# A change to a kernel

A Trainium2 kernel in Tile. Each change is traced through the code before it is run; then its result is given, and at the end why.

## The inputs

From the reference program:

~~~python
D_MODEL = 1024
BATCH = 1
SEQ = 256
DEPTH = 1
GRID_W = 64
CTX_LEN = 256
N_HEADS_M = 4
HEAD_DIM_M = 128
W_M = N_HEADS_M * HEAD_DIM_M
N_HEADS_H = 4
HEAD_DIM_H = 128
W_H = N_HEADS_H * HEAD_DIM_H
CONV_K = 3
CHUNK_M = 64
CHUNK_H = 32
N_EXPERTS = 32
TOP_K = 4
D_EXPERT = D_MODEL
SWIGLU_LIMIT = 7.0
SWIGLU_ALPHA = 1.702
MOE_BLOCK = 256
EPS = 1e-6
SPLIT_SIZES = (2 * W_M, W_M, W_M, W_H, W_H, W_H, 2 * W_H, D_MODEL, D_MODEL, 4 * N_HEADS_M)
SPLIT_POINTS = tuple(np.cumsum(SPLIT_SIZES)[:-1].tolist())
N_IN = int(sum(SPLIT_SIZES))
kernel_name = 'hybrid_mlstm_hgrn2_moe_dit'
_drawn_inputs = setup_inputs
def setup_inputs(seed: int = 0) -> dict:
    key = jax.random.key(seed)
    ks = jax.random.split(key, 32)
    nrm = jax.random.normal
    D, F, E, H = D_MODEL, D_EXPERT, N_EXPERTS, N_HEADS_M
    i_bias = 0.1 * nrm(ks[10], (DEPTH, 2, H))
    f_bias = 3.0 + 3.0 * jax.random.uniform(ks[11], (DEPTH, 2, H))
    b_in = jnp.concatenate([0.02 * nrm(ks[12], (DEPTH, N_IN - 4 * H)),
                            jnp.concatenate([i_bias, f_bias], axis=1).reshape(DEPTH, 4 * H)], axis=-1)
    return {
        'x': nrm(ks[0], (BATCH, SEQ, D)),
        'c': nrm(ks[1], (BATCH, D)),
        'ctx': nrm(ks[2], (BATCH, CTX_LEN, D)),
        'c_ctx': nrm(ks[3], (D,)),
        'w_ada': 0.5 * D ** -0.5 * nrm(ks[4], (DEPTH, D, 6 * D)),
        'b_ada': 0.02 * nrm(ks[5], (DEPTH, 6 * D)),
        'norm_mix_pre': 1.0 + 0.05 * nrm(ks[6], (DEPTH, D)),
        'norm_mix_post': 1.0 + 0.05 * nrm(ks[7], (DEPTH, D)),
        'norm_ffn_pre': 1.0 + 0.05 * nrm(ks[8], (DEPTH, D)),
        'norm_ffn_post': 1.0 + 0.05 * nrm(ks[9], (DEPTH, D)),
        'w_in': D ** -0.5 * nrm(ks[13], (DEPTH, D, N_IN)),
        'b_in': b_in,
        'conv_w': (CONV_K * CONV_K) ** -0.5 * nrm(ks[14], (DEPTH, CONV_K, CONV_K, 2 * W_M)),
        'lb_raw': 0.1 * nrm(ks[15], (DEPTH + 1, 2, W_H)),
        'm_norm': 1.0 + 0.05 * nrm(ks[16], (DEPTH, W_M)),
        'h_norm': 1.0 + 0.05 * nrm(ks[17], (DEPTH, W_H)),
        'w_pa': W_M ** -0.5 * nrm(ks[18], (DEPTH, W_M, D)),
        'w_pb': W_H ** -0.5 * nrm(ks[19], (DEPTH, W_H, D)),
        'w_out': D ** -0.5 * nrm(ks[20], (DEPTH, D, D)),
        'w_router': D ** -0.5 * nrm(ks[21], (DEPTH, D, E)),
        'b_router': 0.01 * nrm(ks[22], (DEPTH, E)),
        'w_gu': D ** -0.5 * nrm(ks[23], (DEPTH, E, D, 2 * F)),
        'b_gu': 0.02 * nrm(ks[24], (DEPTH, E, 2 * F)),
        'w_dn': F ** -0.5 * nrm(ks[25], (DEPTH, E, F, D)),
        'b_dn': 0.02 * nrm(ks[26], (DEPTH, E, D)),
    }
def setup_inputs(seed=0):
    import zlib
    import numpy as np
    out = dict(_drawn_inputs(seed))
    spreads = {}
    factors = {'norm_ffn_post': 3.786, 'lb_raw': 8.0, 'b_router': 4.083, 'b_gu': 8.0, 'b_dn': 8.0}
    for name, (base, spread) in spreads.items():
        noise = np.random.default_rng([zlib.crc32(name.encode()), seed]).standard_normal(out[name].shape)
        drawn = base * np.exp(spread * noise) if base else spread * noise
        out[name] = __import__('jax').numpy.asarray(drawn.astype(out[name].dtype))
    for name, factor in factors.items():
        out[name] = (out[name] * factor).astype(out[name].dtype)
    return out
~~~

## The kernel

This version passes the check below. Parts that the changes do not touch are left out, as marked.

~~~python
from contextlib import ExitStack
import concourse.bass as bass
import concourse.tile as tile
from concourse import mybir
from concourse._compat import with_exitstack
F32 = mybir.dt.float32
F32R = mybir.dt.float32r
BF = mybir.dt.bfloat16
I32 = mybir.dt.int32
U32 = mybir.dt.uint32
AF = mybir.ActivationFunctionType
OP = mybir.AluOpType
AX = mybir.AxisListType
PSUM = bass.MemoryType.PSUM
P = 128
D = 1024
KB = 8
T = 256
NTOK = 512
# ... lines 20 to 27 left out
MQ, MK, MV, MO = 0, 512, 1024, 1536
HQ, HI, HG, HF = 2048, 2560, 3072, 3584
# ... lines 30 to 54 left out
def layer_kernel(ctx: ExitStack, tc, x, c, ctxt, c_ctx, w_ada, b_ada, n_mix_pre, n_mix_post, n_ffn_pre,
                 n_ffn_post, w_in, b_in, conv_w, lb_raw, m_norm, h_norm, w_pa, w_pb, w_out, w_router,
# ... lines 57 to 59 left out
    w_ada, b_ada, w_in, b_in, conv_w = w_ada[0], b_ada[0], w_in[0], b_in[0], conv_w[0]
# ... lines 61 to 65 left out
    def pool(name, space=None, stack=ctx):
        kw = {} if space is None else {"space": space}
        return stack.enter_context(tc.tile_pool(name=name, bufs=1, reuse_waits="tile", **kw))
# ... lines 69 to 72 left out
    ident = cp.tile([P, P], F32, name="ident")
# ... lines 74 to 85 left out
    nwt = [cp.tile([P, w], F32, name=f"nwt{i}") for i, w in enumerate((1,) * 12 + (16,) * 2 + (2,) * 4)]
# ... lines 87 to 90 left out
    B_ADA, N_PRE, B_IN, N_FFN = 0, 48, 56, 108
    CONV, LB, MN, HN = 0, 72, 88, 92
    g2n = keep.tile([P, D], F32, name="g2n")
    xr = keep.tile([P, 4 * D], F32, name="xr")
    x1, h2 = (xr[:, i * 2 * D:(i + 1) * 2 * D].rearrange("p (c d) -> p c d", c=2) for i in range(2))
    hmh = keep.tile([P, 4 * 512], F32, name="hmh")
    h_m, h_h = (hmh[:, i * D:(i + 1) * D].rearrange("p (c f) -> p c f", c=2) for i in range(2))
# ... lines 98 to 100 left out
    psm = pst.enter_context(tc.tile_pool(name="psm", bufs=1, space=PSUM, side="right", reuse_waits="tile"))
# ... lines 102 to 109 left out
    cols = fs.tile([P, 116], F32, name="cols")
    cols2 = fs.tile([P, 96], F32, name="cols2")
    xl = fx.tile([P, KB, NTOK], F32R, name="xl")
    xh = fxh.tile([P, KB, NTOK], F32R, name="xh", tag="c8")
    fps = ExitStack()
    fp = pool("fp", stack=fps)
    qT = fp.tile([P, HM, T], F32, name="qT")
    kT = fp.tile([P, HM, NTOK], F32, name="kT")
    img = [fp.tile([P, 6, 66], F32, name=f"img{i}") for i in range(2)]
    cim = fp.tile([P, 258], F32, name="cim")
    msk = fp.tile([P, NCONST - C_CM], F32, name="msk")
    cmask = msk[:, 0:256].rearrange("p (d t) -> p d t", d=2)
    lmask = msk[:, 256:].rearrange("p (n t) -> p n t", t=32)
    mgb = fp.tile([P, 2], F32, name="mgb")
    wmg = fp.tile([P, KB, 16], F32, name="wmg")
    bvi = fp.tile([P, 2, 512], F32, name="bvi")
    shc = fp.tile([P, 2, KB], F32, name="shc")
    scc = fp.tile([P, 2, KB], F32, name="scc")
    lb = fp.tile([P, 8], F32, name="lb")
    olb = fp.tile([P, 8], F32, name="olb")
    nb = fp.tile([P, 8], F32, name="nb")
# ... lines 131 to 136 stand in the diff
    sp = pool("sp", stack=st)
    rows = sp.tile([P, P], F32, name="rows")
    rowc = bgu[0:16, 0:P]
# ... lines 140 to 155 stand in the diff
    nc.gpsimd.dma_start(rows[108:116], n_ffn_pre[0].rearrange("(a b) -> a b", b=P))
    nc.gpsimd.dma_start(rows2[0:72], conv_w.rearrange("i j (a b) -> (i j a) b", b=P))
    nc.gpsimd.dma_start(rows2[72:88], lb_raw.rearrange("l d (a b) -> (l d a) b", b=P))
    nc.gpsimd.dma_start(rows2[88:92], m_norm[0].rearrange("(a b) -> a b", b=P))
    nc.gpsimd.dma_start(rows2[92:96], h_norm[0].rearrange("(a b) -> a b", b=P))
    for t_ in (mgb, ada_sb, cs):
        nc.vector.memset(t_, 0.0)
    for i in range(2):
        nc.gpsimd.memset(img[i], 0.0)
    nc.gpsimd.memset(cim, 0.0)
    def ada_load(c0, k):
        w = raw_tile()
        nc.sync.dma_start(w, w_ada[k * P:(k + 1) * P, c0:c0 + 2048])
        return w
    def ada_mm(bank, w, k):
        for j in range(4):
            nc.tensor.matmul(bank[32 * j:32 * j + 32, :], cs[:, k, :], w[:, 512 * j:512 * j + 512],
                             start=(k == 0), stop=(k == KB - 1), skip_group_check=True)
    def mm_bank():
        return pmm.tile([P, 512], F32, name="mm", tag="mm", bufs=3)
    def half(w_, k0, nk, c0, n):
        def load():
            w = raw_tile()
            nc.sync.dma_start(w.rearrange("p (k f) -> p k f", f=n),
                              w_[k0 * P:(k0 + nk) * P, c0:c0 + n].rearrange("(k p) f -> p k f", p=P))
            return w
        return load
    n_split = [0]
    def split_tiles():
        n_split[0] += 1
        return [(ring0, ring1)[n_split[0] % 2].tile([P, 2048], F32R, name="wp", tag=t) for t in ("wh", "wl")]
    def split(w, eng):
        hi, lo = split_tiles()
        nc.scalar.copy(hi, w)
        eng.tensor_tensor(lo, w, hi.bitcast(F32), op=OP.subtract)
        return hi, lo
    def mm3(o, ls, rs, late):
        n = len(ls)
        for i, (a, b) in enumerate(((0, 0), (0, 1), (1, 0)) if late == 0 else ((0, 0), (1, 0), (0, 1))):
            for k in range(n):
                nc.tensor.matmul(o, ls[k][a], rs[k][b], start=(i + k == 0), stop=(i == 2 and k == n - 1))
    tc_ = psm.tile([P, 16], F32, name="tc_", tag="tr", bufs=1)
    nc.tensor.transpose(tc_, rowc, ident[0:16, 0:16])
    nc.vector.tensor_copy(csig[:, 1], tc_)
    nc.scalar.activation(csig[:, 0], csig[:, 1], AF.Sigmoid)
    nc.vector.tensor_mul(cs[:, :, 0:2], csig[:, 1].rearrange("p (r k) -> p k r", k=KB),
                         csig[:, 0].rearrange("p (r k) -> p k r", k=KB))
    def columns():
        tcol = psm.tile([P, 116], F32, name="tcol", tag="tr", bufs=1)
# ... lines 205 to 214 stand in the diff
    def rstd_begin(dst, src, n):
        w = dst.shape[-1]
        a, t = (nwt.pop()[:, 0:w] for _ in range(2))
        nc.vector.tensor_scalar(a, src, -0.5 / n, -0.5 * EPS, op0=OP.mult, op1=OP.add)
        nc.scalar.activation(dst, src, AF.Ln, bias=eps, scale=1.0 / n)
        ex = nc.scalar.activation(dst, dst, AF.Exp, scale=-0.5)
        def finish():
            nc.vector.tensor_mul(t, dst, dst)
            nc.vector.tensor_mul(t, t, a)
            nc.vector.scalar_tensor_tensor(dst, t, 1.5, dst, op0=OP.add, op1=OP.mult)
            return ex
        return finish
    def rstd_of(dst, src, n):
        return rstd_begin(dst, src, n)()
    tps = []
# ... lines 230 to 238 left out
    def normalised(toks, r, junk):
        sl = ss[:, 2 * r:2 * r + 2]
        sq = [nc.scalar.activation(junk, toks[:, i], AF.Square, accum_out=sl[:, i:i + 1]) for i in range(2)]
        with exp_table(sq):
            ex = rstd_of(sl, sl, D)
        for i in range(2):
            nc.vector.tensor_scalar(toks[:, i], toks[:, i], sl[:, i:i + 1], None, op0=OP.mult)
        return ex
    def tokens_T(toks):
        for i in range(2):
            for g in range(2):
                tp = psm.tile([P, 4, P], F32, name="tp", tag="A", bufs=2)
                for k in range(4):
                    tps.append(nc.tensor.transpose(tp[:, k], toks[:, i, (4 * g + k) * P:(4 * g + k + 1) * P], ident))
                dst = xs[:, 4 * g:4 * g + 4, i * P:(i + 1) * P]
                if g == 0:
# ... lines 255 to 285 stand in the diff
    hexp = []
    estack = []
    def step(n=1):
        for _ in range(n):
            while work:
                try:
                    next(work[0])
                    break
                except StopIteration:
                    work.pop(0)
    def blocks_T(n, *evac, late=0):
        def run(hi, lo):
            h3, l3 = (a.rearrange("p (k f) -> p k f", k=KB) for a in (hi, lo))
            for j, ev in enumerate(evac):
                def blk(j=j, ev=ev):
                    b = mm_bank()
                    cs_ = slice(j * P, (j + 1) * P)
                    mm3(b[:, 0:n], [(h3[:, k, cs_], l3[:, k, cs_]) for k in range(KB)],
                        [(xh[:, k, 0:n], xl[:, k, 0:n]) for k in range(KB)], late)
                    ev(b)
                yield blk
        return run
    def blocks_N(ev):
        def run(hi, lo):
            h3, l3 = (a.rearrange("p (k f) -> p k f", k=KB) for a in (hi, lo))
            for i in range(2):
                def blk(i=i):
                    b = mm_bank()
                    for c2 in range(2):
                        ts_ = slice((2 * i + c2) * P, (2 * i + c2 + 1) * P)
                        mm3(b[:, c2 * 256:(c2 + 1) * 256], [(xh[:, k, ts_], xl[:, k, ts_]) for k in range(KB)],
# ... lines 317 to 330 left out
    hq_ = hg2.enter_context(tc.tile_pool(name="hq_", bufs=1, side="right", reuse_waits="tile"))
# ... lines 332 to 343 left out
    def ev_hq(j):
        def ev(b):
            sg = hq_.tile([P, T], F32, name="sg", tag="sg", bufs=2)
            with after([cex]):
                sig.append(nc.scalar.activation(sg, b[:, 0:T], AF.Sigmoid, bias=bi(HQ + j * P)))
            nc.vector.scalar_tensor_tensor(hqT[:, j], b[:, 0:T], bi(HQ + j * P), sg, op0=OP.add, op1=OP.mult)
        return ev
    def ev_hf(r):
        def ev(b):
            if r % 4 < 2:
                sig.append(nc.scalar.activation(lf[r], b, AF.Sigmoid, bias=bi(HF + r * P)))
                sig.append(nc.scalar.activation(kk[r], b, AF.Sigmoid, bias=nb[:, r:r + 1], scale=-1.0))
# ... lines 356 to 358 left out
    def ev_hi(cc):
        def ev(b, i):
            nc.vector.tensor_add(hi_sb[:, 2 * i:2 * i + 2, cc * 256:(cc + 1) * 256], b.rearrange("p (c f) -> p c f", c=2),
                                 bvi[:, 1:2, cc * 256:(cc + 1) * 256].to_broadcast([P, 2, 256]))
# ... lines 363 to 366 left out
    def last_heads():
        sg2 = []
        with after(hexp):
            for r in (2, 6, 3, 7):
                sg2.append(nc.scalar.activation(kk[r], lf[r], AF.Sigmoid, scale=-1.0))
                sg2.append(nc.scalar.activation(lf[r], lf[r], AF.Sigmoid))
        estack.append(exp_table(sg2))
# ... lines 374 to 376 left out
    def hgrn_head(h):
        q = hqT[:, h]
        rl = (h, 4 + h)
        A = hq_.tile([P, 2, T], F32, name="A", tag="A_", bufs=1)
        nc.vector.tensor_tensor_scan(A[:, 0], scm[0], lf[rl[0]][:, 0:T], 0.0, OP.mult, OP.add)
        nc.vector.tensor_tensor_scan(A[:, 1, ::-1], scm[1][:, ::-1], lf[rl[1]][:, 0:T][:, ::-1], 0.0, OP.mult, OP.add)
# ... lines 383 to 386 left out
        nc.vector.tensor_tensor_scan(G[:, 0, 0:T - 1][:, ::-1], one, lf[rl[0]][:, T + 1:NTOK][:, ::-1], 0.0, OP.mult, OP.add)
        nc.vector.tensor_tensor_scan(G[:, 1, 1:T], one, lf[rl[1]][:, T:NTOK - 1], 0.0, OP.mult, OP.add)
        hexp.append(nc.scalar.activation(G, G, AF.Exp))
        for d in range(2):
            nc.gpsimd.tensor_tensor(G[:, d], G[:, d], kk[rl[d]][:, T:NTOK], op=OP.mult)
        X = xr[:, 0:14 * T].rearrange("p (d l t) -> p d l t", d=2, t=T)
        Y = hq_.tile([P, 2, 4, P], F32, name="Y", tag="Y", bufs=1)
        q2 = q.rearrange("p (c t) -> p c t", c=2)
        ks = hq_.tile([P, T], F32, name="ks", tag="ks", bufs=1)
        nc.gpsimd.tensor_tensor(ks, kk[rl[0]][:, 0:T], kk[rl[1]][:, 0:T], op=OP.add)
        yield
        for d in range(2):
            qh, kh = (1, 0) if d == 0 else (0, 1)
            for li, B in enumerate(LEVELS):
                a4 = A[:, d].rearrange("p (n u b) -> p n u b", u=2, b=B)
                x4 = X[:, d, li].rearrange("p (n u b) -> p n u b", u=2, b=B)
                n = T // (2 * B)
                ref = a4[:, :, 0, B - 1:B] if d == 0 else a4[:, :, 1, 0:1]
                ref = ref.to_broadcast([P, n, B])
                nc.vector.tensor_sub(x4[:, :, qh], a4[:, :, qh], ref)
                nc.vector.tensor_sub(x4[:, :, kh], ref, a4[:, :, kh])
            hexp.append(nc.scalar.activation(X[:, d], X[:, d], AF.Exp))
# ... lines 409 to 411 left out
            hexp.append(nc.scalar.activation(Y[:, d, 0:2], A[:, d].rearrange("p (c t) -> p c t", c=2), AF.Exp))
            hexp.append(nc.scalar.activation(Y[:, d, 2], A[:, d, last * P:(last + 1) * P], AF.Exp, bias=end))
            hexp.append(nc.scalar.activation(Y[:, d, 3], A[:, d, first * P:(first + 1) * P], AF.Exp, scale=-1.0, bias=end))
# ... lines 415 to 418 left out
        for d in range(2):
            qh, kh = (1, 0) if d == 0 else (0, 1)
            kc = kk[rl[d]][:, 0:T]
            for li, B in enumerate(LEVELS):
                x4 = X[:, d, li].rearrange("p (n u b) -> p n u b", u=2, b=B)
# ... lines 424 to 428 left out
        tr = psm.tile([P, 2, 2, P], F32, name="trh", tag="tr", bufs=1)
        for d in range(2):
            for ch in range(2):
                nc.tensor.transpose(tr[:, d, ch], G[:, d, ch * P:(ch + 1) * P], ident)
        kt = hq_.tile([P, 2, 2, P], F32, name="kt", tag="kt", bufs=1)
        nc.scalar.activation(kt, tr, AF.Identity)
        hs = slice(h * P, (h + 1) * P)
        yield
        so = psm.tile([P, 2, P], F32, name="so", tag="O", bufs=1)
# ... lines 438 to 444 left out
        for ch in range(2):
            blk = pts[:, 3 * ch]
            xl_ = lambda d, li, a, n: X[:, d, li, ch * P + a:ch * P + a + n]
# ... lines 448 to 457 left out
        for ch in range(2):
            db = psm.tile([P, NTERM, 32], F32, name="db", tag="A", bufs=2)
            for tm in range(NTERM):
                for j in range(4):
                    a = ch * P + 32 * j
                    if tm < NTERM - 1:
                        l_ = r_ = X[:, tm % 2, 2 + tm // 2, a:a + 32]
                    else:
                        l_, r_ = ks[:, a:a + 32], q[:, a:a + 32]
# ... lines 467 to 470 left out
            nc.vector.tensor_reduce(ds_, dm.rearrange("p n t -> p t n"), AX.X, OP.add)
            for j in range(4):
                sl = slice(32 * j, 32 * j + 32)
                nc.vector.tensor_copy(pt[sl, 3 * ch, sl], ds_[sl])
        yield
        for ch in range(2):
            o = psm.tile([P, P], F32, name="ho_", tag="O", bufs=1)
# ... lines 478 to 482 left out
    def ev_conv(blk, with_ctx):
        wcol = lambda t: cols2[:, CONV + 8 * t + blk:CONV + 8 * t + blk + 1]
        def ev(b):
            im = img[blk % 2]
            nc.scalar.activation(im[:, 1:5, 1:65], b[:, 0:T].rearrange("p (r w) -> p r w", w=64), AF.Identity,
                                 bias=bi(blk * P))
            y = kT[:, blk - 4] if with_ctx else qT[:, blk]
            y3 = y[:, 0:T].rearrange("p (r w) -> p r w", w=64)
            for t in range(9):
                src = im[:, t // 3:t // 3 + 4, t % 3:t % 3 + 64]
                if t == 0:
                    nc.vector.tensor_scalar(y3, src, wcol(t), None, op0=OP.mult)
                else:
                    nc.vector.scalar_tensor_tensor(y3, src, wcol(t), y3, op0=OP.mult, op1=OP.add)
            if with_ctx:
                nc.scalar.activation(cim[:, 1:257], b[:, T:NTOK], AF.Identity, bias=bi(blk * P))
                for t in range(3):
                    src = cim[:, t:t + T]
                    if t == 0:
                        nc.vector.tensor_scalar(y[:, T:NTOK], src, wcol(3 + t), None, op0=OP.mult)
                    else:
                        nc.vector.scalar_tensor_tensor(y[:, T:NTOK], src, wcol(3 + t), y[:, T:NTOK], op0=OP.mult,
                                                       op1=OP.add)
        return ev
    R36 = 36
    M = {}
    def mlstm_pool():
# ... lines 510 to 512 left out
        M["one"] = one1[0:R36].to_broadcast([R36, NTOK])
        for n in ("gi", "gf", "ga", "gb"):
            M[n] = mp.tile([R36, NTOK], F32, name=n + "_", tag=n + "_")
        M["gcol"] = mp.tile([P, 8, R36], F32, name="gcol")
    def gates():
# ... lines 518 to 520 left out
        b = mm_bank()
# ... lines 522 to 530 left out
        mm3(b, [(wz[:, k], wzl[:, k]) for k in range(KB)], [(xh[:, k], xl[:, k]) for k in range(KB)], 0)
        swap = lambda a: a.rearrange("p (h t) -> p h t", h=2)[:, ::-1, :]
        halves = lambda a: a.rearrange("p (h t) -> p h t", h=2)
        for dst, base, col in ((gi, 0, 0), (gf, 64, 1)):
            nc.scalar.activation(halves(dst[0:4]), swap(b[base:base + 4, :]), AF.Identity)
            nc.scalar.activation(dst[32:36], b[base + 32:base + 36, :], AF.Identity)
            nc.vector.tensor_scalar(dst, dst, mgb[0:R36, col:col + 1], None, op0=OP.add)
# ... lines 538 to 541 left out
        nc.vector.scalar_tensor_tensor(gf, gf, 0.0, ga_, op0=OP.min, op1=OP.subtract)
        nc.vector.tensor_tensor_scan(gb_[0:4], cone[0:4], gf[0:4], 0.0, OP.mult, OP.add)
        nc.vector.tensor_tensor_scan(gb_[32:36, ::-1], cone[32:36], gf[32:36, ::-1], 0.0, OP.mult, OP.add)
# ... lines 545 to 548 left out
        nc.vector.scalar_tensor_tensor(gb_, gb_, -1.0, ga_, op0=OP.mult, op1=OP.subtract)
        nc.vector.tensor_scalar(ga_, ga_, -1.0, None, op0=OP.mult)
        yield
        tg = psm.tile([P, 8, R36], F32, name="tg", tag="tr", bufs=1)
        for i, src in enumerate((gi, gb_)):
            for ch in range(4):
                nc.tensor.transpose(tg[:, 4 * i + ch], src[:, ch * P:(ch + 1) * P], ident[0:R36, 0:R36])
        nc.scalar.activation(gcol[:, 0:4], tg[:, 0:4], AF.Identity)
        nc.scalar.activation(gcol[:, 4:8], tg[:, 4:8], AF.Exp)
    def silu_qk():
        sg = hq_.tile([P, 2, NTOK], F32, name="csg", tag="Y")
        n_ = 0
        for h in range(HM):
            for a, n, sc in ((qT[:, h], T, float(P) ** -0.5), (kT[:, h], NTOK, None)):
                g = sg[:, n_ % 2, 0:n]
                n_ += 1
                sig.append(nc.scalar.activation(g, a, AF.Sigmoid))
# ... lines 566 to 569 left out
    def ev_v(cc):
        def ev(b, i):
            bv = bvi[:, 0:1, cc * 256:(cc + 1) * 256].rearrange("p o (h d) -> p o h d", d=P)
            for c2 in range(2):
                nc.vector.tensor_add(v_sb[:, 2 * i + c2, 2 * cc:2 * cc + 2, 0:P],
# ... lines 575 to 582 left out
    def mlstm_head(h):
        mp, ga_ = M["mp"], M["ga"]
        sA = psm.tile([P, 2, T], F32, name="sA", tag="A", bufs=2)
        sB = psm.tile([P, 2, T], F32, name="sB", tag="A", bufs=2)
# ... lines 587 to 590 left out
        mb = psm.tile([P, 2, T], F32, name="mb", tag="tr", bufs=1)
        for d in range(2):
            lat = slice(T, NTOK) if d == 0 else slice(0, T)
            r = 32 * d + h
            nc.tensor.matmul(mb[:, d], ident[0:R36, r:r + 1].to_broadcast([R36, P]), ga_[:, lat], start=True, stop=True)
# ... lines 596 to 598 left out
        for d in range(2):
            nc.vector.tensor_tensor(nx[:, d, 0:3:2], nm[:, d].rearrange("p (c t) -> p c t", c=2),
                                    cmask[:, d:d + 1].to_broadcast([P, 2, P]), op=OP.add)
            nc.vector.tensor_copy(nx[:, d, 1], nm[:, d, (1 - d) * P:(2 - d) * P])
        yield
        W = []
        for d in range(2):
            wt = mp.tile([P, 7, P], F32, name="wt", tag=f"wt{d}", bufs=1)
            for ch in range(2):
                exps.append(nc.scalar.activation(wt[:, 2 * ch:2 * ch + 2], nm[:, d].rearrange("p (c t) -> p c t", c=2),
                                                 AF.Exp, bias=g_col(d, 0, True, ch, h)))
            lo, hi = ((4, 6), (6, 7)) if d == 0 else ((4, 5), (5, 7))
            for ch, (a, z) in enumerate((lo, hi)):
                exps.append(nc.scalar.activation(wt[:, a:z], nx[:, d, a - 4:z - 4], AF.Exp, bias=g_col(d, 0, False, ch, h)))
# ... lines 613 to 620 left out
            W.append(wt)
        yield
        for tch in range(2):
            o = psm.tile([P, 2, P + 1], F32, name="mo_", tag="O", bufs=1)
            for d in range(2):
# ... lines 626 to 631 left out
                for n, (blk, vch) in enumerate(terms):
# ... lines 633 to 642 left out
            nc.vector.scalar_tensor_tensor(dst, o[:, 1, 0:P], dn2[:, 1:2], dst, op0=OP.mult, op1=OP.add)
# ... lines 644 to 646 left out
    def late_pool():
        hg2.close()
        L["stack"] = ExitStack()
        lp = L["pool"] = L["stack"].enter_context(tc.tile_pool(name="late", bufs=1, side="right", reuse_waits="tile"))
# ... lines 651 to 653 left out
        L["ga"], L["gb"] = (xr[:, i * 2 * D:(i + 1) * 2 * D].rearrange("p (k t) -> p k t", t=T) for i in range(2))
        L["g1n"] = lp.tile([P, D], F32, name="g1n")
        L["hj"] = ada_sb[:, 0]
    def ada_rest():
# ... lines 658 to 660 left out
        for hf in range(2):
            b = mm_bank()
            for k in range(KB):
                ada_mm(b, ada_load(2048 + 2048 * hf, k), k)
                step(1)
            nc.vector.tensor_add(ada_sb[:, hf], ada_sb[:, hf], b)
    def router_columns():
        t = psm.tile([P, 4, P], F32, name="s2t", tag="tr", bufs=1)
        ji = lambda a: a.rearrange("p (j i) -> p j i", j=2)
        for hf, rows_, dst in ((0, slice(64, 128, 32), s2c), (1, slice(0, 64, 32), a2c)):
            for i in range(4):
                nc.tensor.transpose(t[:, i], ada_sb[:, hf, i * P:(i + 1) * P], ident)
            nc.vector.tensor_copy(ji(dst), t[:, :, rows_].rearrange("p i j -> p j i"))
        nc.vector.scalar_tensor_tensor(a2c, a2c, 1.0, cols[:, N_FFN:N_FFN + KB], op0=OP.add, op1=OP.mult)
        b = psm.tile([P, E], F32, name="sbp", tag="tr", bufs=1)
        for k in range(KB):
            nc.tensor.matmul(b, s2c[:, k:k + 1].to_broadcast([P, P]), wr_sb[:, k], start=(k == 0), stop=(k == KB - 1))
        nc.vector.tensor_add(br_sb, br_sb, b)
        nc.vector.tensor_tensor(wr_sb, wr_sb, a2c[:, :, None].to_broadcast([P, KB, E]), op=OP.mult)
    def ada_rows():
        router_columns()
        dr = tc.dram_tile([8, 512], F32, name="dr")
        for hf in range(2):
            nc.sync.dma_start(dr[4 * hf:4 * hf + 4, :], ada_sb[0:P:32, hf])
        for i, dst, vec in ((0, L["g1n"], n_mix_post[0]), (3, g2n, n_ffn_post[0])):
            nc.sync.dma_start(dst, bass.AP(tensor=dr.tensor, offset=dr.offset + 1024 * i, ap=[[0, P], [1, D]]))
            nrm = M["mp"].tile([P, D], F32, name="nrm", tag="wt1")
            nc.sync.dma_start(nrm, bcast_rows(vec, D))
            nc.vector.tensor_mul(dst, dst, nrm)
    def ev_gate(n, c0, blk):
        def ev(b):
            nc.scalar.activation(L[n][:, blk], b[:, 0:T], AF.Identity, bias=bi(c0 + blk * P))
        return ev
# ... lines 694 to 705 stand in the diff
    mv_ = [(win(MV + 256 * cc), blocks_N(ev_v(cc))) for cc in range(2)]
    def to_hgrn():
        silu_qk()
        estack.append(exp_table(sig))
        for r in (0, 4, 1, 5):
            log_f(r)
    def first_heads():
        work.extend(hgrn_head(h) for h in (0, 1))
    def to_last():
        step(100)
        last_heads()
    def to_mlstm():
        step(100)
# ... lines 719 to 727 stand in the diff
    unit(*hf_[2])
    unit(*hf_[3], None, ada_rest)
    unit(*mv_[0], to_last)
    unit(*mv_[1])
    def to_late():
        to_mlstm()
        step(100)
        work.extend(mlstm_head(h) for h in range(HM))
        late_pool()
        ada_rows()
    def head_norms():
        step(100)
        gmo, ghg, gga = (L[n] for n in ("mo", "hg", "ga"))
        hss, hj = yss, L["hj"]
# ... lines 742 to 749 left out
        with after(exps[-8:] + [ex]):
            sg3.append(nc.scalar.activation(gmo, gmo, AF.Sigmoid))
            for j in range(HM):
                sg = hj[:, (j % 2) * T:(j % 2) * T + T]
                sg3.append(nc.scalar.activation(sg, ghg[:, j], AF.Sigmoid))
                nc.gpsimd.tensor_tensor(ghg[:, j], ghg[:, j], sg, op=OP.mult)
            for j in range(2):
                sg3.append(nc.scalar.activation(gga[:, 4 * j:4 * j + 4], gga[:, 4 * j:4 * j + 4], AF.Sigmoid))
        for i, (src, gate, nrm) in enumerate(((h_m, gmo, MN), (h_h, ghg, HN))):
            for h in range(HM):
                tr = psm.tile([P, 2, P], F32, name="tra", tag="A", bufs=2)
                for ch in range(2):
                    sl = src[:, ch, h * P:(h + 1) * P]
                    nc.vector.tensor_scalar(sl, sl, hss[:, 8 * i + 4 * ch + h:8 * i + 4 * ch + h + 1], None, op0=OP.mult)
                    nc.tensor.transpose(tr[:, ch], sl, ident)
                nc.vector.scalar_tensor_tensor(gate[:, h], tr.rearrange("p c t -> p (c t)"),
                                               cols2[:, nrm + h:nrm + h + 1], gate[:, h], op0=OP.mult, op1=OP.mult)
                hi, lo = L["aT"][:, 0, i], L["aT"][:, 1, i]
                nc.scalar.copy(hi[:, h], gate[:, h])
# ... lines 769 to 771 left out
    for c0, n, cnt_ in ((HG, "hg", 2), (MO, "mo", 2), (GA, "ga", 4), (GB, "gb", 4)):
        for cc in range(cnt_):
            unit(win(c0 + 256 * cc), blocks_T(T, ev_gate(n, c0, 2 * cc), ev_gate(n, c0, 2 * cc + 1)),
                 to_late if first else head_norms if (n, cc) == ("gb", 2) else None)
# ... lines 776 to 780 left out
    ctmp = xr[:, 0:3 * D].rearrange("p (c d) -> p c d", c=3)
    nc.sync.dma_start(ctmp[:, 0:2], ctxt.rearrange("(t p) d -> p t d", p=P))
    cex = normalised(ctmp[:, 0:2], 1, ctmp[:, 2])
    def small_loads():
        nc.sync.dma_start(msk, consts[:, C_CM:NCONST])
        nc.sync.dma_start(bvi[:, 0], bcast_rows(b_in[MV:MV + 512], 512))
        nc.sync.dma_start(bvi[:, 1], bcast_rows(b_in[HI:HI + 512], 512))
        nc.sync.dma_start(wmg, w_in[:, MG:MG + 16].rearrange("(k p) f -> p k f", p=P))
        for g, (col, pp) in enumerate(((0, 0), (0, 32), (1, 0), (1, 32))):
            nc.sync.dma_start(mgb[pp:pp + 4, col:col + 1],
                              b_in[MG + 4 * g:MG + 4 * g + 4].rearrange("(a b) -> a b", b=1))
        tmp = hq_.tile([P, 352], F32, name="tmp", tag="Y")
        nc.sync.dma_start(tmp, consts[:, 0:352])
        nc.vector.tensor_copy(tri, tmp[:, C_TRI:C_TRI + P])
        nc.vector.tensor_copy(idb, tmp[:, C_ID:C_ID + P])
        nc.vector.tensor_copy(iot, tmp[:, C_IOT:C_IOT + CAP])
        nc.vector.tensor_copy(ecol, tmp[:, C_ROW:C_ROW + E])
# ... lines 798 to 803 stand in the diff
        with after([cex] if i == 0 else []):
            nxt = prep(units[i + 1]) if i + 1 < len(units) else None
        for blk in u[1](*cur):
            blk()
            step(2 if work and len(work) <= 2 else 1)
        if u[3]:
            u[3]()
        if i == 0:
            with after(sig[-1:] + tps[-1:]):
                bounds()
        if i == 2:
            small_loads()
        cur = nxt
    step(100)
    show("h_m", hmh[:, 0:D])
    show("h_h", hmh[:, D:2 * D])
# ... lines 820 to 828 left out
    hb0, hb2 = (rl.tile([P, 2, D], BF, name=n) for n in ("hb0", "hb2"))
# ... lines 830 to 849 left out
    merges = [half(w_pa, 0, HM, 0, 512), half(w_pb, 0, HM, 0, 512), half(w_pa, 0, HM, 512, 512),
              half(w_pb, 0, HM, 512, 512)]
    mraw = [merges[0]()]
    gu_first = [load_gu(0, i) for i in range(2)]
    mraw.append(merges[1]())
    t, load_c2 = load_gu(0, 2, False)
    gu_first.append(t)
    load_c2(0)
    wout = [half(w_out, 0, KB, 256 * i, 256) for i in range(4)]
# ... lines 859 to 863 left out
    yh, yl = (xl.rearrange("p k t -> p (k t)")[:, i * 2 * D:(i + 1) * 2 * D].rearrange("p (k t) -> p k t", t=T)
              for i in range(2))
    wo = [None] * 4
    def split_out(q_, hl_, eng, w):
        nc.scalar.copy(hl_[0], w)
        eng.tensor_tensor(hl_[1], w, hl_[0].bitcast(F32), op=OP.subtract)
        wo[q_] = [a.rearrange("p (k f) -> p k f", k=KB) for a in hl_]
# ... lines 871 to 873 left out
    gu_first.append(t)
    def parts_of(blks):
        for blk in blks:
            nc.scalar.copy(yh[:, blk], gga[:, blk])
        for blk in blks:
            low_part(blk)
    for n_ in range(4):
# ... lines 881 to 883 left out
        else:
            split_out(0, split_tiles(), nc.vector, w0)
# ... lines 886 to 902 left out
        blks = [slice(4 * q_ + 2 * j2, 4 * q_ + 2 * j2 + 2) for j2 in range(2)]
        for j2, blk in enumerate(blks):
            b = mm_bank()
            for j in range(2):
                cs_ = slice((2 * j2 + j) * P, (2 * j2 + j + 1) * P)
                mm3(b[:, j * T:(j + 1) * T], [(wh_[:, k, cs_], wl_[:, k, cs_]) for k in range(HM)],
# ... lines 909 to 914 left out
    split_out(1, split_tiles(), nc.vector, w1)
# ... lines 916 to 918 left out
    split_out(3, split_tiles(), nc.gpsimd, hmh)
    halves_ = [slice(512 * hf, 512 * hf + 512) for hf in range(2)]
# ... lines 921 to 925 left out
    toks_ = [slice(ch * P, (ch + 1) * P) for ch in range(2)]
    banks_ = {}
    def terms(ch, q_, part, ks):
        b = banks_.setdefault((ch, q_ // 2), None)
        if b is None:
            b = banks_[ch, q_ // 2] = mm_bank()
        l, r = ((0, 0), (1, 0), (0, 1))[part]
        for k in ks:
            nc.tensor.matmul(b[:, (q_ % 2) * 256:(q_ % 2) * 256 + 256], (yh, yl)[l][:, k, toks_[ch]], wo[q_][r][:, k],
                             start=(part == 0 and k == 0), stop=(part == 2 and k == KB - 1), skip_group_check=True)
# ... lines 936 to 941 left out
    def first_norm(ch):
        r1 = yss[:, ch:ch + 1]
        nc.vector.tensor_add(r1, ys2[:, ch, 0:1], ys2[:, ch, 1:2])
        return rstd_begin(r1, r1, D)
    def residual(ch, hf):
        hs_, r1 = halves_[hf], yss[:, ch:ch + 1]
        nc.vector.scalar_tensor_tensor(x1[:, ch, hs_], ybuf[:, ch, hs_], r1, x1[:, ch, hs_], op0=OP.mult, op1=OP.add)
    def second_norm(ch):
        r2 = yss[:, 2 + ch:3 + ch]
        nc.vector.tensor_add(r2, xs2[:, ch, 0:1], xs2[:, ch, 1:2])
        return rstd_begin(r2, r2, D)
# ... lines 953 to 994 left out
    def turned(ch, g):
        tr = psm.tile([P, 4, P], F32, name="trr", tag="A", bufs=2)
        for k in range(4):
            nc.tensor.transpose(tr[:, k], x1[:, ch, (4 * g + k) * P:(4 * g + k + 1) * P], ident)
        return tr
    def logits(ch):
        lT = psm.tile([P, P], F32, name="lT", tag="O", bufs=1)
        for g in range(2):
            for k in range(4):
                nc.tensor.matmul(lT[32 * k:32 * k + 32], wr_sb[:, 4 * g + k], xT[ch][g][:, k], start=(g == 0),
                                 stop=(g == 1), skip_group_check=True)
        return lT
    def logits_back(ch, lT):
        l_sb = trT[:, ch * P:(ch + 1) * P]
        nc.scalar.copy(l_sb, lT)
        lgs[ch] = psm.tile([P, 4, E], F32, name="lgs", tag="tr", bufs=1)
        nc.tensor.transpose(lgs[ch].rearrange("p k e -> p (k e)"), l_sb, ident)
    def select(ch):
        nc.vector.tensor_reduce(lsum[:, ch], lgs[ch].rearrange("p k e -> p e k"), AX.X, OP.add)
        nc.vector.scalar_tensor_tensor(lg[:, ch], lsum[:, ch], yss[:, 2 + ch:3 + ch], br_sb, op0=OP.mult, op1=OP.add)
# ... lines 1015 to 1017 left out
        nc.vector.tensor_tensor(eq[:, ch], ecol[:, None, :].to_broadcast([P, 4, E]),
                                idf[:, ch, 0:4, None].to_broadcast([P, 4, E]), op=OP.is_equal)
        with nc.allow_low_precision("sums of at most one 1"):
            nc.vector.tensor_reduce(mbf[:, ch], eq[:, ch].rearrange("p j e -> p e j"), AX.X, OP.add)
    def biases(e, n=CAP):
        G = P // n
        W = D // G
        banks = [p_.tile([P, 512], F32, name=t, tag=t, bufs=1 + (t == "sc"))[:, 0:W]
                 for p_, t in (((pb, "pg"), (pb, "pu")) if n == CAP else ((pb, "dn"), (pm, "sc")))]
        for u in range(2):
            for g in range(G):
                j, c0 = divmod(D * u + W * g, 512)
                nc.tensor.matmul(banks[u][n * g:n * g + n, :], ident[:, 4 * e + j:4 * e + j + 1].to_broadcast([P, n]),
                                 bgu[:, c0:c0 + W], start=True, stop=False, skip_group_check=True)
        return banks
    def token_slots(ch):
        nc.vector.tensor_scalar(big[:, ch], mbf[:, ch], -BIG, BIG, op0=OP.mult, op1=OP.add)
        nc.vector.tensor_add(R[:, ch], rk[:, ch], big[:, ch])
        nc.vector.tensor_scalar(oh0[:, ch], iot, R[:, ch, 0:1], None, op0=OP.is_equal)
    def part(i, ch, hf, eng=nc.scalar):
        d, h, x_, r2 = hb[i][:, ch, halves_[hf]], h2[:, ch, halves_[hf]], x1[:, ch, halves_[hf]], yss[:, 2 + ch:3 + ch]
        if i == 2:
            eng.tensor_tensor(d, h, hb1[:, ch, halves_[hf]], op=OP.subtract)
        elif i == 1:
            nc.scalar.copy(d, h)
        else:
            nc.scalar.activation(d, x_, AF.Identity, scale=r2)
    def rest(ch, hf, eng):
        h, x_, r2, h0 = h2[:, ch, halves_[hf]], x1[:, ch, halves_[hf]], yss[:, 2 + ch:3 + ch], hb0[:, ch, halves_[hf]]
        if eng is nc.vector:
            eng.scalar_tensor_tensor(h, x_, r2, h0, op0=OP.mult, op1=OP.subtract)
        else:
            eng.tensor_scalar(h, x_, r2, None, op0=OP.mult)
            eng.tensor_tensor(h, h, h0, op=OP.subtract)
    def first_tokens(ch):
        for i in range(3):
            for k in range(KB):
                nc.tensor.matmul(xp[:, k], hb[i][:, ch, k * P:(k + 1) * P], oh0[:, ch],
                                 start=(ch == 0 and i == 0 and k == 0), stop=(ch == 1 and i == 2), skip_group_check=True)
# ... lines 1057 to 1064 left out
    nc.scalar.copy(xT[0][0], t00)
    nc.scalar.copy(xT[0][1], t01)
# ... lines 1067 to 1079 left out
    nc.scalar.copy(xT[1][1], t11)
# ... lines 1081 to 1086 left out
    rk = psm.tile([P, 3, E], F32, name="rk", tag="O", bufs=1)
# ... lines 1088 to 1128 left out
    nc.vector.tensor_scalar(big[:, 0, 0:4], big[:, 0, 0:4], float(CAP), None, op0=OP.add)
    nc.vector.tensor_reduce(cmax, big[:, 0], AX.X, OP.max)
# ... lines 1131 to 1133 left out
    nc.vector.tensor_reduce(tsm, tw, AX.X, OP.add)
# ... lines 1135 to 1137 left out
    nc.vector.tensor_tensor(eq, eq, tw[:, :, :, None].to_broadcast(shape), op=OP.mult)
    nc.vector.tensor_reduce(wsel, eq.rearrange("p c j e -> p c e j"), AX.X, OP.add)
# ... lines 1140 to 1147 left out
    spread = nc.gpsimd.tensor_copy(wT4, wsel.unsqueeze(2).to_broadcast([P, 2, 4, E]))
    def sum_bias():
        wtp = pm.tile([P, T], F32, name="wtp", tag="sc", bufs=2)
        for ch in range(2):
            nc.tensor.transpose(wtp[:, ch * P:(ch + 1) * P], wT4[:, ch].rearrange("p j e -> p (j e)"), ident)
        nc.vector.tensor_copy(wT, wtp)
        for q_ in range(4):
            b = pm.tile([P, 2, 256], F32, name="b", tag="sc", bufs=2)
            ps_ = slice(32 * q_, 32 * q_ + 32)
# ... lines 1157 to 1160 left out
    def load_gus(e):
        gu = gu_first if e == 0 else []
        while len(gu) < 4:
            gu.append(load_gu(e, len(gu)))
# ... lines 1165 to 1192 left out
    def gate_up(e, banks, gu, xg, n=CAP, between=()):
        G = P // n
        W = D // G
        for k in range(KB):
            if k in between:
                between[k]()
            for u in range(2):
                for g in range(G):
                    c0 = D * u + W * g
                    nc.tensor.matmul(banks[u][n * g:n * g + n, :], xg[:, k], gu[k // 2][:, k % 2, c0:c0 + W],
                                     start=False, stop=(k == KB - 1), skip_group_check=True)
# ... lines 1204 to 1207 left out
        nc.vector.scalar_tensor_tensor(u, u, 1.0, g, op0=OP.add, op1=OP.mult)
        nc.vector.tensor_mul(u, u, s)
        return u
    def act_T(u, n=CAP):
# ... lines 1212 to 1214 left out
        for j in range(J):
            nc.tensor.transpose(tp[:, j].rearrange("p g c -> p (g c)"), u[:, j * P:(j + 1) * P], ident)
# ... lines 1217 to 1220 left out
    def down_mm(dn, aT_, hf, n=CAP):
# ... lines 1222 to 1224 left out
        for j in range(J):
            for g in range(G):
                i = J * g + j
                nc.tensor.matmul(b[n * g:n * g + n, :], aT_[:, j, g], dn[i // 4][:, i % 4, hf * 512:hf * 512 + 512],
                                 start=(j == 0), stop=(j == J - 1), skip_group_check=True)
        nc.scalar.copy(ys[0], b)
        nc.vector.tensor_sub(ys[1], b, ys[0].bitcast(F32))
    def scatter(e, ohT, hf, first=False):
        for ch in range(2):
# ... lines 1234 to 1239 left out
            else:
                nc.vector.scalar_tensor_tensor(dst, s, wsel[:, ch, e:e + 1], dst, op0=OP.mult, op1=OP.add)
    def more_slots(e, gu, dn, first):
        nc.vector.tensor_scalar(R[:, :, e], R[:, :, e], -float(first), None, op0=OP.add)
# ... lines 1244 to 1248 left out
    def down_last(e, dn, aT_, ohT):
        b = pb.tile([P, 512], F32, name="dn", tag="dn")
        for g in range(2):
            for j in range(4):
                for hf in range(2):
                    nc.tensor.matmul(b[64 * hf:64 * hf + 64, :], aT_[:, j, g], dn[g][:, j, hf * 512:hf * 512 + 512],
                                     start=(g == 0 and j == 0), stop=(g == 1 and j == 3), skip_group_check=True)
        estack.append(exp_table([nc.scalar.copy(ys[0], b)]))
        nc.vector.tensor_sub(ys[1], b, ys[0].bitcast(F32))
        for ch in range(2):
            for hf in range(2):
                ps_ = slice(64 * hf, 64 * hf + 64)
# ... lines 1261 to 1264 left out
                nc.vector.scalar_tensor_tensor(dst, s, wsel[:, ch, e:e + 1], dst, op0=OP.mult, op1=OP.add)
# ... lines 1266 to 1275 left out
    for e in range(E):
# ... lines 1277 to 1279 left out
        if prev:
            pe, pdn, pu, paT, pohT = prev
            k = 1 if 1 < e <= NE else 4
            def first_half():
                if pe < NE:
                    paT.append(act_T(pu))
# ... lines 1286 to 1311 left out
    order = [i for n, i in enumerate(order) if n not in ((6 * E - 1) % NR, (6 * E - 2) % NR)]
# ... lines 1313 to 1320 left out
    e, dn, _, aT_, ohT = prev
    down_last(e, dn, aT_[0], ohT)
    for ch in range(2):
        r = yss[:, 4 + ch:5 + ch]
        nc.vector.tensor_add(r, yss[:, 2 * ch:2 * ch + 1], yss[:, 2 * ch + 1:2 * ch + 2])
        rstd_of(r, r, D)
        for hf in range(2):
            hs_ = slice(512 * hf, 512 * hf + 512)
# ... lines 1329 to 1333 left out
_INS = ["x", "c", "ctx", "c_ctx", "w_ada", "b_ada", "norm_mix_pre", "norm_mix_post", "norm_ffn_pre", "norm_ffn_post",
        "w_in", "b_in", "conv_w", "lb_raw", "m_norm", "h_norm", "w_pa", "w_pb", "w_out", "w_router", "b_router",
        "w_gu", "b_gu", "w_dn", "b_dn"]
_OUTS = [((1, 256, 1024), "float32")]
def kernel(**inputs):
# ... lines 1339 to 1345 left out
    for name in _INS + ["consts"]:
        a = _constants() if name == "consts" else _np.ascontiguousarray(inputs[name])
        arrays[f"in_{name}_dram"] = a
        args.append(nc.dram_tensor(f"in_{name}_dram", a.shape, _mybir.dt.from_np(a.dtype), kind="ExternalInput").ap())
    for i, (shape, dtype) in enumerate(_OUTS):
        dt = _mybir.dt.from_np(_np.dtype(dtype))
        args.append(nc.dram_tensor(f"out_{i}_dram", shape, dt, kind="ExternalOutput").ap())
# ... lines 1353 to 1356 left out
~~~

## The check

Each version is built for the chip and then run in the instruction-level simulator with its race detector on. The run must end, and the outputs must be finite and agree with the reference within bounds. A version can fail by a data race, a semaphore race, a deadlock, NaN or inf, wrong values, a read of memory that it has not written, or a refusal by the build. The simulator fills memory that was never written with NaN and refuses most reads of bytes that still belong to an earlier tile. Tile gives a tile its slot at its first write; tiles of one tag take their slots in the order in which the code first writes them, while other ready work may be reordered; a deadlock over slots is found when the kernel is built.

## Change 1, to the kernel above

~~~diff
--- before.py
+++ after.py
@@ -131,6 +131,7 @@
     ss = fp.tile([P, 4], F32, name="ss")
     cs = fp.tile([P, KB, 32], F32, name="cs")
     csig = fp.tile([P, 2, 16], F32, name="csig")
+    msum = fp.tile([P, 4, 2], F32, name="msum")
     def raw_tile():
         return ringr.tile([P, 2048], F32, name="w", tag="w", bufs=2)
     st = ExitStack()
@@ -140,16 +141,17 @@
     rows2 = sp.tile([P, P], F32, name="rows2")
     x_sb = x1
     mrow = bgu
-    ada_w = [sp.tile([P, 2048], F32, name=f"aw{k}") for k in range(KB)]
-    def ada_first(k):
-        nc.sync.dma_start(ada_w[k], w_ada[k * P:(k + 1) * P, 0:2048])
+    def ada_cols(i):
+        t = sp.tile([P, KB, 512], F32, name="aw", tag="aw", bufs=2)
+        for h in range(2):
+            nc.sync.dma_start(t[:, :, 256 * h:256 * h + 256], w_ada[:, D * h + 256 * i:D * h + 256 * i + 256]
+                              .rearrange("(k p) f -> p k f", p=P))
+        return t
     nc.sync.dma_start(ident, consts[:, C_ID:C_ID + P])
-    ada_first(0)
-    nc.scalar.dma_start(rowc[0:8], c[0].rearrange("(a b) -> a b", b=P))
-    nc.scalar.dma_start(rowc[8:16], c_ctx.rearrange("(a b) -> a b", b=P))
+    nc.sync.dma_start(rowc[0:8], c[0].rearrange("(a b) -> a b", b=P))
+    nc.sync.dma_start(rowc[8:16], c_ctx.rearrange("(a b) -> a b", b=P))
+    ada_w = [ada_cols(0)]
     nc.sync.dma_start(x_sb, x.rearrange("(t p) d -> p t d", p=P))
-    for k in range(1, KB):
-        ada_first(k)
     nc.gpsimd.dma_start(rows[0:48], b_ada.rearrange("(a b) -> a b", b=P))
     nc.gpsimd.dma_start(rows[48:56], n_mix_pre[0].rearrange("(a b) -> a b", b=P))
     nc.gpsimd.dma_start(rows[56:108], b_in[0:6656].rearrange("(a b) -> a b", b=P))
@@ -205,10 +207,10 @@
         nc.tensor.transpose(tcol, rows[0:116], ident[0:116, 0:116])
         nc.vector.tensor_copy(cols, tcol)
         nc.vector.tensor_scalar(nb, cols[:, B_IN + HF // P:B_IN + HF // P + 8], -1.0, None, op0=OP.mult)
-    def bounds():
         tcol2 = psm.tile([P, 96], F32, name="tcol2", tag="O", bufs=1)
         nc.tensor.transpose(tcol2, rows2[0:96], ident[0:96, 0:96])
         nc.vector.tensor_copy(cols2, tcol2)
+    def bounds():
         nc.vector.tensor_sub(lb, cols2[:, LB:LB + 8], cols2[:, LB + 8:LB + 16])
         nc.scalar.activation(olb, lb, AF.Sigmoid, scale=-1.0)
         nc.scalar.activation(lb, lb, AF.Sigmoid)
@@ -255,31 +257,55 @@
                     nc.vector.tensor_copy(dst, tp)
                 else:
                     nc.scalar.copy(dst, tp)
-    def modulate(r):
-        for k in range(KB):
+    def modulate(r, ks=range(KB)):
+        for k in ks:
             sl = slice(r * T, (r + 1) * T)
             nc.vector.tensor_scalar(xh[:, k, sl], xs[:, k], scc[:, r, k:k + 1], shc[:, r, k:k + 1], op0=OP.mult,
                                     op1=OP.add)
             nc.scalar.activation(xs[:, k], xs[:, k], AF.Identity, scale=scc[:, r, k:k + 1], bias=shc[:, r, k:k + 1])
             nc.vector.tensor_sub(xl[:, k, sl], xs[:, k], xh[:, k, sl].bitcast(F32))
+    def win(c0):
+        return half(w_in, 0, KB, c0, 256)
+    NF = 3
+    fw = []
+    for i, c0 in enumerate((HQ, HQ + 256, MQ)):
+        w = win(c0)()
+        ada_w.append(ada_cols(i + 1))
+        hl_ = split_tiles() if i < 2 else [sp.tile([P, 2048], F32R, name=n) for n in ("w2h", "w2l")]
+        nc.scalar.copy(hl_[0], w)
+        nc.vector.tensor_tensor(hl_[1], w, hl_[0].bitcast(F32), op=OP.subtract)
+        fw.append([a.rearrange("p (k f) -> p k f", k=KB) for a in hl_])
     normalised(x_sb, 0, h2[:, 0])
     tokens_T(x_sb)
     with after(tps[-1:]):
         columns()
-    bank = mm_bank()
-    for k in range(KB):
-        ada_mm(bank, ada_w[k], k)
-    nc.vector.tensor_copy(mrow, bank)
-    mt = psm.tile([P, 4, P], F32, name="mt", tag="tr", bufs=1)
-    for s in range(4):
-        tps.append(nc.tensor.transpose(mt[:, s], mrow[:, s * P:(s + 1) * P], ident))
-    mv_ = mt.rearrange("p s (j r) -> p j s r", r=32)
-    sc4 = lambda a: a.rearrange("p (j s) -> p j s", s=4)
-    for r in range(2):
-        nc.vector.tensor_add(sc4(scc[:, r]), mv_[:, 2:4, :, r], sc4(cols[:, B_ADA + 8:B_ADA + 16]))
-        nc.vector.scalar_tensor_tensor(scc[:, r], scc[:, r], 1.0, cols[:, N_PRE:N_PRE + 8], op0=OP.add, op1=OP.mult)
-        nc.vector.tensor_add(sc4(shc[:, r]), mv_[:, 0:2, :, r], sc4(cols[:, B_ADA:B_ADA + 8]))
-    modulate(0)
+    fb = [mm_bank() for _ in range(NF)]
+    for i in range(4):
+        bank = psm.tile([P, 512], F32, name="ada", tag="O", bufs=1)
+        for s in range(2):
+            for j in range(4):
+                nc.tensor.matmul(bank[32 * j:32 * j + 32, :], cs[:, 2 * j + s, :], ada_w[i][:, 2 * j + s],
+                                 start=(s == 0), stop=(s == 1), skip_group_check=True)
+        nc.vector.tensor_copy(mrow, bank)
+        mt = psm.tile([P, 4, P], F32, name="mt", tag="tr", bufs=1)
+        for s in range(4):
+            tps.append(nc.tensor.transpose(mt[:, s], mrow[:, s * P:(s + 1) * P], ident))
+        nc.vector.tensor_reduce(msum, mt.rearrange("p s (j r) -> p s r j", r=32)[:, :, 0:2], AX.X, OP.add)
+        two = slice(2 * i, 2 * i + 2)
+        col = lambda c0: cols[:, c0 + 2 * i:c0 + 2 * i + 2][:, None, :].to_broadcast([P, 2, 2])
+        rs_ = lambda h: msum[:, 2 * h:2 * h + 2].rearrange("p s r -> p r s")
+        nc.vector.tensor_add(shc[:, :, two], rs_(0), col(B_ADA))
+        nc.vector.tensor_add(scc[:, :, two], rs_(1), col(B_ADA + 8))
+        nc.vector.scalar_tensor_tensor(scc[:, :, two], scc[:, :, two], 1.0, col(N_PRE), op0=OP.add, op1=OP.mult)
+        ks = (2 * i, 2 * i + 1)
+        modulate(0, ks)
+        for u in range(NF):
+            for k in ks:
+                for j in range(2):
+                    cs_ = slice(j * P, (j + 1) * P)
+                    for n, (a, b) in enumerate(((0, 0), (0, 1), (1, 0))):
+                        nc.tensor.matmul(fb[u][:, j * T:(j + 1) * T], fw[u][a][:, k, cs_], (xh, xl)[b][:, k, 0:T],
+                                         start=(k + j + n == 0), stop=(k == KB - 1 and n == 2), skip_group_check=True)
     bi = lambda col: cols[:, B_IN + col // P:B_IN + col // P + 1]
     work = []
     sig = []
@@ -694,12 +720,10 @@
     units = []
     def unit(load, run, before=None, after_=None):
         units.append((load, run, before, after_))
-    def win(c0):
-        return half(w_in, 0, KB, c0, 256)
     def ctx_tokens():
         tokens_T(ctmp[:, 0:2])
         modulate(1)
-    mq_ = [(win(MQ + 256 * cc), blocks_T(T, ev_conv(2 * cc, False), ev_conv(1 + 2 * cc, False))) for cc in range(2)]
+    mq_ = [None if cc == 0 else (win(MQ + 256 * cc), blocks_T(T, ev_conv(2 * cc, False), ev_conv(1 + 2 * cc, False))) for cc in range(2)]
     mk_ = [(win(MK + 256 * cc), blocks_T(NTOK, ev_conv(4 + 2 * cc, True), ev_conv(5 + 2 * cc, True))) for cc in range(2)]
     hf_ = [(win(HF + 128 * r), blocks_T(NTOK, ev_hf(r), ev_hf(r + 1))) for r in (0, 4, 2, 6)]
     hi_ = [(win(HI + 256 * cc), blocks_N(ev_hi(cc))) for cc in range(2)]
@@ -719,9 +743,7 @@
         mlstm_pool()
         work.append(gates())
         step(2)
-    for cc in range(2):
-        unit(win(HQ + 256 * cc), blocks_T(T, ev_hq(2 * cc), ev_hq(2 * cc + 1), late=1 - cc), None, cc and ctx_tokens)
-    for u in (mq_[0], hf_[0], mq_[1], mk_[0], hf_[1], mk_[1]):
+    for u in (mq_[1], hf_[0], mk_[0], hf_[1], mk_[1]):
         unit(*u)
     unit(*hi_[0], to_hgrn)
     unit(*hi_[1], None, first_heads)
@@ -798,6 +820,10 @@
         nc.sync.dma_start(wr_sb, w_router.rearrange("(k p) e -> p k e", p=P))
         nc.sync.dma_start(br_sb, bcast_rows(b_router, E))
         nc.sync.dma_start(bgu, b_gu.rearrange("e (j f) -> (e j) f", f=512))
+    first_ev = [ev_hq(j) for j in range(4)] + [ev_conv(0, False), ev_conv(1, False)]
+    for i in (4, 5, 0, 1, 2, 3):
+        first_ev[i](fb[i // 2][:, (i % 2) * T:(i % 2 + 1) * T])
+    ctx_tokens()
     for i, u in enumerate(units):
         if u[2]:
             u[2]()
~~~

### Trace

1. The diff, in order:
   - `fp` gains `msum` [P,4,2].
   - Eight `aw{k}` tiles become `ada_cols(i)`, tag `aw`, bufs=2, [P,8,512]. The `rowc` loads move to `nc.sync`.
   - The `tcol2` transpose and the `cols2` copy move from `bounds` into `columns`.
   - `modulate` takes `ks`, and `win` moves up.
   - Three weight blocks (HQ, HQ+256, MQ) are loaded and split into `fw`: two through `split_tiles`, one into `w2h`/`w2l` in `sp`.
   - The ada block becomes four passes with PSUM tags `O` and `tr`, and three `mm` banks `fb` accumulate alongside.
   - `mq_[0]` becomes None, and the HQ and `mq_[0]` units go.
   - `first_ev` evacuates `fb`, and `ctx_tokens()` runs before the unit loop.

2. Space. Before, `sp` held 8 × 8192 B = 65536 B of ada weights. Now it holds 2 × 16384 + 2 × 8192 = 49152 B, and `msum` adds 32 B. SBUF use falls. In PSUM, `ada` is [P,512] F32, 2048 B, one bank. Tag `O` was already one padded bank with bufs=1, and `mm` keeps its three. The space question closes.

3. Slots of `aw`. Writes run: `ada_cols(0)` at the top, (1) after the HQ load, (2) after the HQ+256 load, (3) after the MQ load. With two slots, tile 2 takes tile 0's slot, yet the matmuls reading `ada_w[0]` are written in the code after tile 2's DMAs. Is there a cycle? Tile 2 needs the i=0 ada matmuls. Those need `cs` (from `rowc` through `tc_` and `csig`), `ada_w[0]`, and tag `O` freed by the `tcol2` copy. `tcol2` waits on `rows2` and, through `after(tps[-1:])`, on the last transpose of x. None of these needs tile 2 or 3. Tile 3 needs the i=1 matmuls, which need tile 1 in slot 1 and the `mrow` copy of pass 0.

4. Could tile 2's DMA, blocked on a slot, hold up the MQ load behind it on `nc.sync`, which feeds `fw[2]`? Even in code order on that queue it would wait only for the i=0 ada matmuls, which precede every `fb` matmul and, of the `aw` tiles, need only `ada_w[0]`. `x_sb` and `rowc` are loaded ahead of it. Ready work may also be scheduled past it. Tile 3's DMA waits for the i=1 ada matmuls. Those come in the code after the i=0 `fb` matmuls, which need `fw[2]`, whose load is ahead of tile 3. The later `ctmp` load is behind both and feeds neither. No cycle is found.

5. Ring and raw slots. Raw tag `w` has two slots. The third load waits only for the first split's two readers, written before it. `n_split` goes to 1 (`ring1`) and 2 (`ring0`), and the third split uses `sp`. The next `split_tiles` call gives 3, so `ring1`, whose readers are the u=0 matmuls, and those are already in the code. If the omitted lines prepare unit 0 before `first_ev`, only `fw` readers gate it, not the evacuations. The call itself is not printed.

6. The ada sum by hand. For i=0, `s` runs 0,1 and `j` 0..3. Quadrant j receives k=2j with start, then k=2j+1 with stop. Each start clears bits in its own quadrant only, as the Trainium skill's PSUM page gives the zero region. So quadrant j holds a partial sum over two k. After transposition, `mt[:, s]` has columns j*32+r. The view `p s r j`, cut to r 0:2, is [P,4,2,4], and the reduce over j gives [P,4,2], adding k=0..7. `cs` columns 2..31 are zero from the memset, and only r=0,1 are used.

7. Column meaning. `ada_cols(i)` puts shift columns 256i..256i+255 in 0:256 and scale columns D+256i.. in 256:512. Thus s=0,1 are shift blocks 2i,2i+1 and s=2,3 are scale blocks 2i,2i+1. `rs_(0)` and `rs_(1)` turn these to (r,s), matching `shc[:, :, two]`, [P,2,2]. At i=3, `two` is 6:8 and `col(B_ADA + 8)` reads columns 14:16. `col(N_PRE)` reads 54:56, inside the 48..55 rows. The add and the `1.0` plus norm product match the removed formula. VectorE takes at most one PSUM tensor input; the reduce has one and the adds read SBUF.

8. The `fb` groups. Start holds only at k=0, j=0, n=0, which clears the whole bank. The j=1 half starts with no flag: does it add stale data? Its bits were cleared by the j=0 start, so its first write overwrites its own 256 columns, and j=0 sets bits only on columns 0:256. Both halves need the same `fw` and `xh`/`xl`, and the Trainium skill's tensor page says matmuls complete in program order. Passes i=0..3 cover k 0..7. The pairs (0,0),(0,1),(1,0) are the three split products of `mm3`. Stop falls at k=7, n=2.

9. Input of those matmuls. `modulate(0, ks)` writes `xh` and `xl` for k=2i,2i+1, columns 0:256, before the same pass reads them. It reads `xs` filled by `tokens_T(x_sb)`, and `scc`/`shc` entries written just above it. `ctx_tokens` later overwrites `xs`, after its last reader in the code, and writes columns 256:512 of `xh`/`xl`. Its `ctmp` aliases `x1`, whose transposes come earlier.

10. `mrow` and `rowc` share `bgu`. `rowc` is read by `tc_` before the first `mrow` write. Each pass's copy follows the previous pass's transposes in the access history. The b_gu load in `small_loads` comes later. Ordered by the tracked WAR edges.

11. `cols2` and evacuation. `ev_conv(0)` in `first_ev` needs `cols2`, which moved into `columns`. `rows2[0:96]` is filled by 72+16+4+4 rows. `ev_conv` indices 4,5 read `fb[2]` halves (MQ blocks 0,1), and 0..3 read `fb[0]`, `fb[1]` (HQ j 0..3). `img` is zeroed earlier, `cols` biases exist, and `cex` is defined. The `hqT` allocation is not printed; it stands in the earlier omitted part.

12. Unit order. The loop is now mq1, hf0, mk0, hf1, mk1, hi0. `bounds` after i=0 finds a nonempty `sig` and precedes `to_hgrn`. `small_loads` after i=2 (mk0) still precedes hi0, the first printed user of `bvi`. `ctx_tokens` precedes hf0, which reads all 512 columns. `mq_[0]`, now None, has no later printed use.

13. Lifetime of `w2h`/`w2l` and `aw`: the last reads lie in the four-pass loop. The close of `st` is unprinted; it likely comes past every new reader.

14. Forecast: no certain fault was met. The riskiest new access is `ada_cols(2)` writing a slot whose readers come later in the code. It closes because those readers need only `ada_w[0]`, `cs` and tag `O`. A build deadlock on that slot is the residual risk. The version is expected to pass.

Verdict before the run: it passes the check (chance of passing: 77 in 100).

### Result

The version passed the check.

## Why change 1 passed

A near version read memory that it had not written, or went out of bounds:

~~~text
RuntimeError: Attempt to read data for sbuf tensor cols2_131 (id: 43) accessed memory that's uninitialized
~~~

From that version to this one:

~~~diff
--- before.py
+++ after.py
@@ -208,8 +208,8 @@
         nc.vector.tensor_copy(cols, tcol)
         nc.vector.tensor_scalar(nb, cols[:, B_IN + HF // P:B_IN + HF // P + 8], -1.0, None, op0=OP.mult)
-    def bounds():
         tcol2 = psm.tile([P, 96], F32, name="tcol2", tag="O", bufs=1)
         nc.tensor.transpose(tcol2, rows2[0:96], ident[0:96, 0:96])
         nc.vector.tensor_copy(cols2, tcol2)
+    def bounds():
         nc.vector.tensor_sub(lb, cols2[:, LB:LB + 8], cols2[:, LB + 8:LB + 16])
         nc.scalar.activation(olb, lb, AF.Sigmoid, scale=-1.0)
~~~

The place where it could most easily have broken is `cols2`. The change evacuates the MQ block early: `first_ev` runs `ev_conv(0, False)` and `ev_conv(1, False)` before the unit loop, and `ev_conv` reads `cols2[:, CONV + 8 * t + blk:CONV + 8 * t + blk + 1]` for its nine taps. Before the change, `cols2` was written in `bounds()`, called in the loop after the blocks of unit 0, and the first `ev_conv` came in a later unit.

In the near version the three lines that write `tcol2` and copy it into `cols2` still stand under `def bounds():`. The call at `if i == 0:` then comes in the code after the reads in `first_ev`. Tile orders accesses as the code writes them, so nothing makes those reads wait for a later write. The message names the tensor: `cols2_131 ... accessed memory that's uninitialized`. It does not name the reader; that is likely the first convolution tap.

In this version `nc.vector.tensor_copy(cols2, tcol2)` stands in `columns()`, called before the four ada passes and so before `first_ev`. `bounds()` keeps only the `lb` and `olb` work. The rule, a write must precede its first read in the code, comes from the check and the message.

On a chip. No chip run of this version is shown, and a pass in the simulator leaves that open.

The trace in hindsight. The forecast was right. Step 11 decided it: it names `ev_conv(0)` in `first_ev` as the reader of `cols2` and the move into `columns` as its cover, and 72+16+4+4 does give the 96 rows transposed. Step 14 nevertheless ranks the `aw` slot as riskiest; the near version broke at `cols2`. Step 12's order "mq1, hf0, mk0, hf1, mk1, hi0" matches the code. Steps 5 and 11 rest partly on left-out lines (the first `prep` call, the `hqT` allocation), and step 13 infers the close of `st`. The pass settles, for the build and the simulator, the doubt over a slot deadlock on `aw`.

To carry over. When a change moves a consumer ahead of a loop, list every tensor it reads and check that each one's writer is called earlier in the code, including writers inside helpers that are called later.
